# A change to a kernel

A Trainium2 kernel in Tile. Each change is traced through the code before it is run; then its result is given, and at the end why.

## The inputs

From the reference program:

~~~python
D_MODEL = 2048
BATCH = 1
SEQ = 256
DEPTH = 2
N_RET_HEADS = 8
RET_HEAD_DIM = 128
RET_WIDTH = N_RET_HEADS * RET_HEAD_DIM
N_MLA_HEADS = 8
MLA_NOPE_DIM = 128
MLA_ROPE_DIM = 64
MLA_QK_DIM = MLA_NOPE_DIM + MLA_ROPE_DIM
MLA_V_DIM = 128
MLA_Q_RANK = 512
MLA_KV_RANK = 512
MLA_WIDTH = N_MLA_HEADS * MLA_V_DIM
MIX_WIDTH_A = RET_WIDTH + MLA_WIDTH
SPLIT_A = (RET_WIDTH, 2 * RET_WIDTH, 3 * RET_WIDTH,
           3 * RET_WIDTH + MLA_Q_RANK,
           3 * RET_WIDTH + MLA_Q_RANK + MLA_KV_RANK,
           3 * RET_WIDTH + MLA_Q_RANK + MLA_KV_RANK + MLA_ROPE_DIM)
IN_WIDTH_A = SPLIT_A[-1] + MIX_WIDTH_A
CONV_WIDTH = D_MODEL
CONV_KERNEL = 31
IN_WIDTH_C = 3 * CONV_WIDTH
CHUNK = 128
Q_BLOCK = 128
ROPE_BASE = 10000.0
EPS = 1e-6
N_EVEN = (DEPTH + 1) // 2
N_ODD = DEPTH // 2
kernel_name = 'hybrid_retention_mla_conformer'
_drawn_inputs = setup_inputs
def setup_inputs(seed: int = 0) -> dict:
    key = jax.random.key(seed)
    ks = jax.random.split(key, 24)
    f32 = jnp.float32
    def nrm(k, shape, scale):
        return jax.random.normal(k, shape, f32) * scale
    def gain(k, shape):
        return 1.0 + 0.02 * jax.random.normal(k, shape, f32)
    x = jax.random.normal(ks[0], (BATCH, SEQ, D_MODEL), f32)
    offs = jax.random.randint(ks[1], (BATCH, 1), 0, 1024, dtype=jnp.int32)
    positions = offs + jnp.arange(SEQ, dtype=jnp.int32)[None, :]
    E, O = N_EVEN, N_ODD
    return {
        'x': x,
        'positions': positions,
        'a_norm_g': gain(ks[2], (E, D_MODEL)),
        'a_w_in': nrm(ks[3], (E, D_MODEL, IN_WIDTH_A), D_MODEL ** -0.5),
        'a_q_a_norm_g': gain(ks[4], (E, MLA_Q_RANK)),
        'a_w_q_b': nrm(ks[5], (E, MLA_Q_RANK, N_MLA_HEADS * MLA_QK_DIM), MLA_Q_RANK ** -0.5),
        'a_kv_a_norm_g': gain(ks[6], (E, MLA_KV_RANK)),
        'a_w_kv_b': nrm(ks[7], (E, MLA_KV_RANK, N_MLA_HEADS * (MLA_NOPE_DIM + MLA_V_DIM)), MLA_KV_RANK ** -0.5),
        'a_q_norm_g': gain(ks[8], (E, MLA_QK_DIM)),
        'a_k_norm_g': gain(ks[9], (E, MLA_QK_DIM)),
        'a_ret_norm_g': gain(ks[10], (E, RET_WIDTH)),
        'a_w_out': nrm(ks[11], (E, MIX_WIDTH_A, D_MODEL), MIX_WIDTH_A ** -0.5),
        'c_norm_g': gain(ks[12], (O, D_MODEL)),
        'c_w_in': nrm(ks[13], (O, D_MODEL, IN_WIDTH_C), D_MODEL ** -0.5),
        'c_conv_w': nrm(ks[14], (O, CONV_KERNEL, CONV_WIDTH), CONV_KERNEL ** -0.5),
        'c_conv_b': 0.02 * jax.random.normal(ks[15], (O, CONV_WIDTH), f32),
        'c_ln_g': gain(ks[16], (O, CONV_WIDTH)),
        'c_ln_b': 0.02 * jax.random.normal(ks[17], (O, CONV_WIDTH), f32),
        'c_w_out': nrm(ks[18], (O, CONV_WIDTH, D_MODEL), CONV_WIDTH ** -0.5),
    }
def setup_inputs(seed=0):
    import zlib
    import numpy as np
    out = dict(_drawn_inputs(seed))
    spreads = {}
    factors = {'a_norm_g': 3.225,
     'a_q_a_norm_g': 8.0,
     'a_kv_a_norm_g': 8.0,
     'a_q_norm_g': 8.0,
     'a_k_norm_g': 8.0,
     'a_ret_norm_g': 20.629,
     'c_norm_g': 6.096,
     'c_conv_b': 11.728,
     'c_ln_g': 26.868,
     'c_ln_b': 26.642}
    for name, (base, spread) in spreads.items():
        noise = np.random.default_rng([zlib.crc32(name.encode()), seed]).standard_normal(out[name].shape)
        drawn = base * np.exp(spread * noise) if base else spread * noise
        out[name] = __import__('jax').numpy.asarray(drawn.astype(out[name].dtype))
    for name, factor in factors.items():
        out[name] = (out[name] * factor).astype(out[name].dtype)
    return out
~~~

## The kernel

This version passes the check below. Parts that the changes do not touch are left out, as marked.

~~~python
from contextlib import ExitStack
import concourse.bass as bass
import concourse.bacc as bacc
import concourse.tile as tile
from concourse import mybir
F32 = mybir.dt.float32
F32R = mybir.dt.float32r
I32 = mybir.dt.int32
AF = mybir.ActivationFunctionType
ALU = mybir.AluOpType
AX = mybir.AxisListType
PSUM = bass.MemoryType.PSUM
P = 128
T = 256
D = 2048
KT = D // P
EPS = 1e-6
HEADS = 8
RKS = 4
NOPE = 128
ROPE = 64
QK = NOPE + ROPE
# ... lines 23 to 29 stand in the diff
C1 = 6.28125
C2 = 0.0019340515136718750
C3 = TWO_PI - C1 - C2
HALF_PI = 1.5707963267948966
PI_LO = 3.1415925
CA = dict(g=0, invp=16, sgn=17, inv=18)
CA_N = 18 + 32
CB = dict(qa=0, kva=4, ret=8, qn=16, kn=17, cg=18, cb=34, lg=50, lb=66, qr=82, kr=146, cw=210)
CB_1 = 210
CB_N = CB_1 + KT * TAPS
def body(ctx, tc, a):
    nc = tc.nc
    act = nc.scalar.activation
    V = nc.vector
    G = nc.gpsimd
    wpool = ctx.enter_context(tc.tile_pool(name="wpool", bufs=1))
    spool = ctx.enter_context(tc.tile_pool(name="spool", bufs=1))
    cpool = ctx.enter_context(tc.tile_pool(name="cpool", bufs=1))
    tpool = ctx.enter_context(tc.tile_pool(name="tpool", bufs=6))
    mpool = ctx.enter_context(tc.tile_pool(name="mpool", bufs=2))
    psm = ctx.enter_context(tc.tile_pool(name="psm", bufs=4, space=PSUM))
    psx = ctx.enter_context(tc.tile_pool(name="psx", bufs=4, space=PSUM))
    uid = [0]
    def nm(s):
        uid[0] += 1
        return f"{s}_{uid[0]}"
    def slot(i, dt=F32):
        return spool.tile([P, 2048], dt, tag=f"s{i}", name=nm(f"s{i}"))
    def tmp():
        return tpool.tile([P, 512], F32, tag="t", name=nm("t"))
    def small(n=16):
        return mpool.tile([P, n], F32, tag=f"m{n}", name=nm("m"), bufs=12)
    def mmps():
        return psm.tile([P, 512], F32, tag="mm", name=nm("mm"))
    def auxps():
        return psx.tile([P, 512], F32, tag="aux", name=nm("aux"))
    def ts(out, in0, s1, s2, op0, op1, eng=None):
        (eng or V).tensor_scalar(out=out, in0=in0, scalar1=s1, scalar2=s2, op0=op0, op1=op1)
    def tt(out, in0, in1, op, eng=None):
        (eng or V).tensor_tensor(out=out, in0=in0, in1=in1, op=op)
    def stt(out, in0, s, in1, op0, op1):
        V.scalar_tensor_tensor(out=out, in0=in0, scalar=s, in1=in1, op0=op0, op1=op1)
    def two(ap):
        return ap.rearrange("p (a t) -> p a t", a=2)
    def both(ap, n=2):
        return ap.unsqueeze(1).broadcast_to((ap.shape[0], n, ap.shape[1]))
    clock = [0]
    due = []
# ... lines 78 to 83 stand in the diff
            conv_on[0]()
        while True:
            ready = [e for e in due if e[0] <= clock[0] and e[2] is not None]
            if not ready:
                return
# ... lines 89 to 102 stand in the diff
            self.units.append((ap, eng))
            return len(self.units) - 1
        def dma_to(self, u):
            while self.dma_n < min(u + 1, len(self.units)):
# ... lines 107 to 114 stand in the diff
            u, h = divmod(i, 2)
            n = self.units[u][0].shape[1] // 2
            return u, h, n
        def hi_to(self, j):
            while self.hi_n < min(j + 1, 2 * len(self.units)):
                u, h, n = self.part(self.hi_n)
                if h == 0:
                    self.dma_to(u + 2)
                hi = wpool.tile([P, n], F32R, tag="whi", name=nm("whi"), bufs=5)
                act(hi[:, :], self.raw[u][:, h * n:(h + 1) * n], AF.Copy)
                self.hi[self.hi_n] = hi
                self.hi_n += 1
        def lo_to(self, j):
            while self.lo_n < min(j + 1, 2 * len(self.units)):
                u, h, n = self.part(self.lo_n)
                lo = wpool.tile([P, n], F32R, tag="wlo", name=nm("wlo"), bufs=4)
                tt(lo[:, :], self.raw[u][:, h * n:(h + 1) * n], self.hi[self.lo_n][:, :].bitcast(F32),
                   ALU.subtract, self.units[u][1])
                self.lo[self.lo_n] = lo
                self.lo_n += 1
        def half(self, u, h):
# ... lines 136 to 140 left out
    st = Stream()
# ... lines 142 to 144 left out
        mm(ps, lh, rh, start=start, stop=False, skip_group_check=True)
        mm(ps, lh, rl, start=False, stop=False, skip_group_check=True)
        mm(ps, ll, rh, start=False, stop=stop, skip_group_check=True)
    def rs_chain(out, src, dim):
        n = out.shape[1]
        pn = out.shape[0]
        def t():
            return tmp()[:pn, :n] if n > 16 else small()[:pn, :n]
        v = t()
        ts(v, src, 1.0 / dim, EPS, ALU.mult, ALU.add)
        y = t()
        act(y, v, AF.Ln)
        act(y, y, AF.Exp, scale=-0.5)
        q = t()
        stt(q, y, -0.5, y, ALU.mult, ALU.mult)
        tt(q, q, v, ALU.mult)
        stt(out, q, 1.5, y, ALU.add, ALU.mult)
    u_cq = [st.add(a["w_first"][u], V) for u in range(8)]
    u_ckv = [st.add(a["w_in"][i], V) for i in range(4)]
    u_rv = [[st.add(a["w_rv"][2 * c + h], V) for h in range(2)] for c in range(4)]
    u_qk, u_b = {}, {}
    for h in range(HEADS):
        u_qk[h] = [st.add(a["w_in"][4 + 2 * h + i], V) for i in range(2)]
        if h < 7:
            u_b[h] = st.add(a["w_qb"][h] if h < 3 else a["w_kvb"][(2, 3, 0, 1)[h - 3]], V)
    u_gate = [st.add(a["w_in"][20 + i], V) for i in range(16)]
    u_out = [st.add(a["w_out"][i], V) for i in range(16)]
    u_ab = [st.add(a["c_in"][i], G) for i in range(32)]
    u_cg = [st.add(a["c_in"][32 + i], G) for i in range(16)]
    u_co1 = [st.add(a["c_out1"][i], G) for i in range(8)]
    u_co2 = [st.add(a["c_out2"][i], G) for i in range(8)]
    ca = cpool.tile([P, CA_N], F32, name="ca")
    cb = cpool.tile([P, CB_N], F32, name="cb")
    ident = cpool.tile([P, P], F32, name="ident")
    amask = cpool.tile([P, T], F32, name="amask")
    ones = cpool.tile([P, P], F32, name="ones")
    posi = slot(11, I32)
    G.memset(ones[:, :], 1.0)
    nc.sync.dma_start(ca[:, :], a["ca"])
    xr = [slot(0), slot(1)]
    xh = [slot(2, F32R), slot(3, F32R)]
# ... lines 186 to 213 stand in the diff
    def token_cols(dst, acc, dim):
        ps = auxps()
        for t in range(2):
            nc.tensor.matmul(ps[:, t:t + 1], acc[:, t * P:(t + 1) * P], ones[:, 0:1], start=True, stop=True)
        rs_chain(dst, ps[:, 0:2], dim)
    def bcast_rs(dst, acc, dim):
        n = dst.shape[1]
        ps = auxps()
        nc.tensor.matmul(ps[:, :n], ones[:, :], acc, start=True, stop=True)
        rs_chain(dst, ps[:, :n], dim)
    def kgroup(units, ncols, nk, rhs, hook=None):
        banks = [mmps() for _ in range(ncols // 2)]
        total = len(units) * nk
        k = 0
        for u in units:
            for h in range(2):
                hi, lo = st.half(u, h)
                for i in range(nk // 2):
                    if hook:
                        hook(k)
                    for c in range(ncols):
                        o = (i * ncols + c) * P
                        mm3(banks[c // 2][:, (c % 2) * T:(c % 2 + 1) * T],
# ... lines 237 to 239 left out
        return banks
    def col(ps, u, rhs):
        for h in range(2):
            hi, lo = st.half(u, h)
# ... lines 244 to 246 left out
    def pair(us, rhs):
        ps = mmps()
        for c in range(2):
            col(ps[:, c * T:(c + 1) * T], us[c], rhs)
        return ps
    def xrhs(k):
        return kk(xh, k), kk(xl, k)
    ch = slot(7, F32R)
    cl = slot(8, F32R)
    rc = cpool.tile([P, 4], F32, name="rc")
    cosR, sinR = e0[:, 0:T], e0[:, T:2 * T]
    rt = e0[:, 512:1024].rearrange("p (w t s d) -> p w t s d", w=2, t=2, s=2)
    krope = e0[:, 1024:1152].rearrange("p (t d) -> p t d", t=2)
    kbase = e0[:, 1152:1280].rearrange("p (t d) -> p t d", t=2)
    x_split(0)
    st.hi_to(1)
    st.lo_to(1)
    x_split(1)
    st.hi_to(3)
    st.lo_to(2)
    def first_hook(k):
        if k % 2 == 0 and k // 2 + 2 < 8:
            x_split(k // 2 + 2)
    cq = kgroup(u_cq, 4, 2, xrhs, first_hook)
    craw = []
# ... lines 272 to 316 stand in the diff
            g = cb[:, CB["qr"] + 64 * w:CB["qr"] + 64 * w + 64]
            for t in range(2):
                c32, s32 = cos[:, T + 32 * t:T + 32 * t + 32], sin[:, T + 32 * t:T + 32 * t + 32]
# ... lines 320 to 338 stand in the diff
        for uh in range(2):
            for h in range(2):
                hi, lo = st.half(u_rv[c][uh], h)
                for i in range(4):
                    k = uh * 8 + h * 4 + i
                    w = slice(i * RVC, (i + 1) * RVC)
                    rh, rl = xrhs(k)
                    for t in range(2):
                        tk = slice(t * P, (t + 1) * P)
                        mm3(pst[t][:, :RVC], (rh[:, tk], rl[:, tk]), (hi[:, w], lo[:, w]), k == 0, k == KT - 1)
        for t in range(2):
            n = RVC if c < 3 else 208
            act(vret[:, t * 1024 + c * RVC:t * 1024 + c * RVC + n], pst[t][:, 0:n], AF.Copy, scale=Rt[:, t:t + 1])
            if c == 3:
                act(krope[:, t, :], pst[t][:, 208:272], AF.Copy, scale=Rt[:, t:t + 1])
    ksq = cpool.tile([P, 2], F32, name="ksq")
    for t in range(2):
        m = tmp()
        act(m[:, 128:192], krope[:, t, :], AF.Square, accum_out=ksq[:, t:t + 1])
        tt(m[:, 0:64], krope[:, t, :], rt[:, 1, t, 0, :], ALU.mult)
        tt(m[:, 64:96], krope[:, t, 32:64], rt[:, 1, t, 1, 0:32], ALU.mult)
        tt(m[:, 96:128], krope[:, t, 0:32], rt[:, 1, t, 1, 32:64], ALU.mult)
        tt(kbase[:, t, :], m[:, 0:64], m[:, 64:128], ALU.add)
    retn = slot(13)
    ring = slot(1)
    def ret_rope(h, ps):
        m1 = ring[:, (h % 2) * 512:(h % 2) * 512 + 512]
        m2 = tmp()
        tt(two(m1), two(ps[:, :]), both(cosR), ALU.mult)
        tt(two(m2[64:128, :]), two(ps[0:64, :]), both(sinR[0:64, :]), ALU.mult)
        tt(two(m2[0:64, :]), two(ps[64:128, :]), both(sinR[64:128, :]), ALU.mult)
        tt(m1, m1, m2[:, :], ALU.add)
        return m1
    def ret_scores(h, m1):
        sps = auxps()
# ... lines 374 to 376 left out
        tt(s[:, 0:T], sps[:, 0:T], dmask[:, h * T:(h + 1) * T], ALU.mult)
        tt(s[:, T:T + P], sps[:, T:T + P], dmask[:, h * T:h * T + P], ALU.mult)
        later(2, lambda: ret_out(h, s))
    rbank = [None]
    def ret_out(h, s):
        if h % 2 == 0:
            rbank[0] = auxps()
# ... lines 384 to 387 left out
        if h % 2 == 1:
            sqr = tmp()
            act(sqr[:, :], rps[:, :], AF.Square)
            later(1, lambda: ret_norm(h - 1, rps, sqr))
    def ret_norm(h0, rps, sqr):
        rr = tmp()
        bcast_rs(rr[:, :], sqr[:, :], P)
        for i in range(2):
            h = h0 + i
            stt(retn[:, h * T:(h + 1) * T], rps[:, i * T:(i + 1) * T], cb[:, CB["ret"] + h:CB["ret"] + h + 1],
                rr[:, i * T:(i + 1) * T], ALU.mult, ALU.mult)
    vm = slot(11)
    qkr = slot(12)
    qT = slot(14)
    kT = []
    rT = slot(6)
    def bproj(u, base):
        pst = [mmps(), mmps()]
        for h in range(2):
            hi, lo = st.half(u, h)
            for i in range(2):
                k = 2 * h + i
                w = slice(i * 512, (i + 1) * 512)
                for t in range(2):
                    sl = slice(base + k * T + t * P, base + k * T + (t + 1) * P)
                    mm3(pst[t][:, :], (ch[:, sl], cl[:, sl]), (hi[:, w], lo[:, w]), k == 0, k == 3)
        return pst
    def evac_tok(dst, off, pst, which):
        for t in range(2):
            o = t * 1024 + off if which != 2 else t * 512
            r = rc[:, 2 * (which == 1) + t:2 * (which == 1) + t + 1]
# ... lines 419 to 446 stand in the diff
            b3 = m2[:, :].rearrange("p (h d) -> p h d", h=8)
            tt(a3, o3, both(rt[:, 0, t, 0, :], 8), ALU.mult)
# ... lines 449 to 456 stand in the diff
            for t in range(2):
                o = t * 1024 + (2 * hp + i) * P
                nc.tensor.transpose(ps[:, i * T + t * P:i * T + (t + 1) * P], nope[:, o:o + P], ident[:, :])
        act(dst[:, hp * 512:(hp + 1) * 512], ps[:, :], AF.Copy, scale=cb[:, CB["qn"] + which:CB["qn"] + which + 1])
    def transpose_rope(which, pp):
        ps = auxps()
        for i in range(2):
            for t in range(2):
# ... lines 465 to 473 stand in the diff
            later(lag + 2, lambda pp=pp: transpose_rope(which, pp))
    nope = slot(0)
    for h in range(HEADS):
        m1 = ret_rope(h, pair(u_qk[h], xrhs))
        later(4, lambda h=h, m1=m1: ret_scores(h, m1))
        if h < 3:
            pst = bproj(u_b[h], 0)
            if h < 2:
# ... lines 482 to 488 stand in the diff
                evac_tok(vm, (h - 3) * 512, pst, 1)
            else:
                if h == 5:
                    nope = slot(0)
# ... lines 493 to 499 stand in the diff
        sps = auxps()
        rb = (h % 2) * 64
        ro = (h // 2) * T
        qn = qT[:, h * T:(h + 1) * T]
        kn = kT[0][:, h * T:(h + 1) * T]
        qr = rT[rb:rb + 64, ro:ro + T]
        kr = rT[rb:rb + 64, 1024 + ro:1024 + ro + T]
        mm = nc.tensor.matmul
        mm(sps[:, 0:P], qn[:, 0:P], kn[:, 0:P], start=True, stop=False)
        mm(sps[:, 0:P], qr[:, 0:P], kr[:, 0:P], start=False, stop=True)
        mm(sps[:, P:384], qn[:, P:T], kn, start=True, stop=False)
        mm(sps[:, P:384], qr[:, P:T], kr, start=False, stop=True)
        s = asl[0][:, (h % 3) * 384:(h % 3 + 1) * 384]
        mx = small()
        cols = [(0, P), (P, 384)]
        for t in range(2):
            c0, c1 = cols[t]
            V.tensor_tensor_reduce(out=s[:, c0:c1], in0=sps[:, c0:c1], in1=amask[:, T - (c1 - c0):T], scale=1.0, scalar=-3.0e38,
                                   op0=ALU.add, op1=ALU.max, accum_out=mx[:, t:t + 1])
        V.tensor_scalar(out=mx[:, 2:4], in0=mx[:, 0:2], scalar1=-SCALE, scalar2=None, op0=ALU.mult)
        for t in range(2):
            c0, c1 = cols[t]
            act(s[:, c0:c1], s[:, c0:c1], AF.Exp, bias=mx[:, 2 + t:3 + t], scale=SCALE, accum_out=mx[:, 4 + t:5 + t])
        later(1, lambda: att_scale(h, s, mx, cols))
    def att_scale(h, s, mx, cols):
        V.reciprocal(mx[:, 6:8], mx[:, 4:6])
        for t in range(2):
            c0, c1 = cols[t]
            V.tensor_scalar(out=s[:, c0:c1], in0=s[:, c0:c1], scalar1=mx[:, 6 + t:7 + t], scalar2=None, op0=ALU.mult)
        later(2, lambda: att_transpose(h, s))
    def att_transpose(h, s):
        pt = auxps()
        for i in range(3):
            nc.tensor.transpose(pt[:, i * P:(i + 1) * P], s[:, i * P:(i + 1) * P], ident[:, :])
        pT = asl[0][:, 1152 + (h % 2) * 384:1152 + (h % 2 + 1) * 384]
        act(pT, pt[:, 0:384], AF.Copy)
        later(1, lambda: att_out(h, pT))
    def att_out(h, pT):
        ops = auxps()
        nc.tensor.matmul(ops[:, 0:T], vm[:, h * P:(h + 1) * P], pT[:, 0:T], start=True, stop=False)
        nc.tensor.matmul(ops[:, P:T], vm[:, 1024 + h * P:1024 + (h + 1) * P], pT[:, T:384], start=False, stop=True)
# ... lines 541 to 586 stand in the diff
    yl = [slot(4, F32R), slot(5, F32R)]
    nh = [slot(6, F32R), slot(1, F32R)]
    nl = []
    e1 = cpool.tile([P, 1280], F32, tag="e", name="e1")
    acc = e1[:, 0:512]
    R1 = cpool.tile([P, T], F32, tag="R", name="R1")
    def cg(k):
        return cb[:, CB["cg"] + k:CB["cg"] + k + 1]
    for j in range(8):
        ps = pair(u_out[2 * j:2 * j + 2], mrhs)
        o = (j % 4) * 512
        xs = x1[j // 4][:, o:o + 512]
        tt(xs, ps[:, :], xs, ALU.add)
        for i in range(2):
            k = 2 * j + i
            act(kk(yh, k), kk(x1, k), AF.Copy, scale=cg(k))
            stt(kk(yl, k), kk(x1, k), cg(k), kk(yh, k).bitcast(F32), ALU.mult, ALU.subtract)
        if j == 0:
            act(acc, xs, AF.Square)
        else:
            m = tmp()
            act(m[:, :], xs, AF.Square)
            tt(acc, acc, m[:, :], ALU.add)
    tt(acc[:, 0:T], acc[:, 0:T], acc[:, T:512], ALU.add)
# ... lines 611 to 625 stand in the diff
        return kk(nh, k), kk(nl, k)
    UP = TAPS - 1 + T
    upt = [slot(13), slot(9), slot(10)]
    def upad(c, lo, n):
        o = (c % 7) * UP + lo
        return upt[c // 7][:, o:o + n]
# ... lines 632 to 647 stand in the diff
    def ds(q):
# ... lines 649 to 673 stand in the diff
        tt(s2[:, 0:T], s2[:, 0:T], s2[:, T:512], ALU.add)
        later(2, norm_conv)
    def norm_conv():
        lps = auxps()
        nc.tensor.matmul(lps[:, 0:T], ones[:, :], s1[:, 0:T], start=True, stop=True)
        nc.tensor.matmul(lps[:, T:512], ones[:, :], s2[:, 0:T], start=True, stop=True)
        mu = tmp()
        V.tensor_scalar(out=mu[:, 0:T], in0=lps[:, 0:T], scalar1=1.0 / D, scalar2=None, op0=ALU.mult)
        m = tmp()
        tt(m[:, 0:T], mu[:, 0:T], mu[:, 0:T], ALU.mult)
        stt(m[:, 0:T], m[:, 0:T], -float(D), lps[:, T:512], ALU.mult, ALU.add)
        ls = cpool.tile([P, T], F32, tag="R", name="ls")
        rs_chain(ls[:, :], m[:, 0:T], D)
        zh.extend([slot(4, F32R), slot(5, F32R)])
        zl.extend([slot(9, F32R), slot(10, F32R)])
        for j in range(8):
            z_todo.append(lambda j=j: z_pair(j, mu, ls))
        z_run()
    gates = [0]
    z_todo = []
    def z_run():
        while z_todo and 8 - len(z_todo) < gates[0]:
            z_todo.pop(0)()
    def z_pair(j, mu, ls):
        o = (j % 4) * 512
        d = ds(j)
        tt(two(d), two(d), both(mu[:, 0:T]), ALU.subtract)
        tt(two(d), two(d), both(ls[:, :]), ALU.mult)
        for i in range(2):
            k = 2 * j + i
            act(kk(dd, k), kk(dd, k), AF.Silu, bias=cb[:, CB["lb"] + k:CB["lb"] + k + 1],
                scale=cb[:, CB["lg"] + k:CB["lg"] + k + 1])
# ... lines 706 to 725 stand in the diff
        act(sg[:, T:512], sg[:, T:512], AF.Sigmoid)
        tt(upad(c, TAPS - 1, T), sg[:, 0:T], sg[:, T:512], ALU.mult)
        conv_add(c)
    def glu(c, ps):
        sg = tmp()
        act(sg[:, 0:T], ps[:, T:512], AF.Sigmoid)
        def f():
            tt(upad(c, TAPS - 1, T), ps[:, 0:T], sg[:, 0:T], ALU.mult)
# ... lines 734 to 756 stand in the diff
    for j in range(8):
        ps = pair(u_cg[2 * j:2 * j + 2], nrhs)
        o = (j % 4) * 512
# ... lines 760 to 768 stand in the diff
        for i in range(n):
            w = 512 // n
            o = (j % 4) * 512 + i * w
            xs = x1[j // 4][:, o:o + w]
            tt(xs, ps[:, i * w:(i + 1) * w], xs, ALU.add)
            nc.sync.dma_start(a["out"][:, j * 512 + i * w:j * 512 + (i + 1) * w], xs)
    banks = kgroup(u_co1, 8, 2, zrhs)
    for j in range(4):
        store(j, banks[j], 1)
    for c in range(8):
        ps = mmps()
        col(ps[:, 0:T], u_co2[c], zrhs)
        xs = x1[1][:, c * T:(c + 1) * T]
        tt(xs, ps[:, 0:T], xs, ALU.add)
        nc.sync.dma_start(a["out"][:, 2048 + c * T:2048 + (c + 1) * T], xs)
def layout(i):
    import numpy as np
    f = np.float32
    A = lambda n: np.asarray(i[n])
    o = {}
# ... lines 789 to 801 left out
    pos = A("positions")[0]
    o["pos"] = np.concatenate([np.broadcast_to(pos[None, :], (P, T)), pos.reshape(2, P).T], 1)
    w = A("a_w_in")[0]
    rq, rk, rv, cq, ckv, kr, gate = np.split(w, [1024, 2048, 3072, 3584, 4096, 4160], axis=1)
    o["w_first"] = kmaj(cq, 2)
    qk = np.stack([rq.reshape(D, HEADS, P), rk.reshape(D, HEADS, P)], 2).reshape(D, -1)
    o["w_in"] = colt(np.concatenate([ckv, qk, gate], 1))
    o["w_rv"] = chunks(np.concatenate([rv, kr], 1), RVC).reshape(4, P, 2, -1).transpose(0, 2, 1, 3).reshape(8, P, -1)
    qb = A("a_w_q_b")[0].reshape(512, HEADS, QK)
    qb = np.concatenate([qb[:, :, :NOPE].reshape(512, -1), qb[:, :, NOPE:].reshape(512, -1)], 1)
    o["w_qb"] = chunks(qb, 512).reshape(3, P, -1)
    kvb = A("a_w_kv_b")[0].reshape(512, HEADS, 2 * P)
# ... lines 814 to 817 left out
    ca_, cb_, cg_ = np.split(cw, 3, axis=1)
# ... lines 819 to 832 left out
    cwt = A("c_conv_w")[0].T.reshape(KT, P, TAPS).transpose(1, 0, 2).reshape(P, -1)
    o["cb"] = np.concatenate([feat(A("a_q_a_norm_g")[0]), feat(A("a_kv_a_norm_g")[0]), feat(A("a_ret_norm_g")[0]),
                              qn[:P, None], kn[:P, None], feat(A("c_norm_g")[0]), feat(A("c_conv_b")[0]),
                              feat(A("c_ln_g")[0]), feat(A("c_ln_b")[0]), rows(qn[P:]), rows(kn[P:]), cwt], 1)
    o["ident"] = np.eye(P, dtype=f)
    tri = np.where(np.arange(P)[None, :] <= np.arange(P)[:, None], 0.0, -1e30).astype(f)
    o["amask"] = np.concatenate([np.zeros((P, P), f), tri], 1)
    lg = np.log1p(-(2.0 ** (-5.0 - np.arange(HEADS))))
    rel = (np.arange(T)[None, :] - np.arange(P)[:, None]).astype(np.float64)
    dm = np.where(rel >= 0, np.exp(lg[:, None, None] * np.maximum(rel, 0.0)[None]), 0.0) * P ** -0.5
    o["dmask"] = dm.transpose(1, 0, 2).reshape(P, -1).astype(f)
# ... lines 844 to 863 left out
~~~

## The check

Each version is built for the chip and then run in the instruction-level simulator with its race detector on. The run must end, and the outputs must be finite and agree with the reference within bounds. A version can fail by a data race, a semaphore race, a deadlock, NaN or inf, wrong values, a read of memory that it has not written, or a refusal by the build. The simulator fills memory that was never written with NaN and refuses most reads of bytes that still belong to an earlier tile. Tile gives a tile its slot at its first write; tiles of one tag take their slots in the order in which the code first writes them, while other ready work may be reordered; a deadlock over slots is found when the kernel is built. The race detector takes semaphore waits and drains, with what follows from them, as order. Queue order serves between TensorE's matmuls and transposes, except in the row-tile case below; on another engine it does not order a compute instruction's write after an earlier compute instruction's read, whatever the distance. It also counts as data races, when nothing orders them, two engines on one PSUM bank and 32-partition quadrant, reads included; two matmuls from different row tiles of one tiling mode into one bank and quadrant; and two Pool instructions in which different Q7 cores both read or both write the same 16 partitions, the cores being counted from each operand's start partition. A wait on an engine's compute instruction covers its earlier compute instructions. Most reads of SBUF or PSUM bytes last written under another tensor's name are refused, padding included.

## Change 1, to the kernel above

~~~diff
--- before.py
+++ after.py
@@ -23,7 +23,8 @@
 SCALE = QK ** -0.5
 TAPS = 31
 RVC = 272
-TAP_RATE = 6.4
+TAP_US = 0.4
+TICK_US = 2.6
 ENG = {mybir.EngineType.PE, mybir.EngineType.Activation, mybir.EngineType.DVE}
 MAGIC = 12582912.0
 TWO_PI = 6.283185307179586
@@ -78,6 +79,7 @@
     def later(n, fn):
         due.append((clock[0] + n, len(due), fn))
     conv_on = [None]
+    lanes = [[], []]
     def tick():
         clock[0] += 1
         if conv_on[0]:
@@ -89,14 +91,18 @@
             e = min(ready, key=lambda e: e[:2])
             due[e[1]] = (e[0], e[1], None)
             e[2]()
+    def seq(start, steps, per=1):
+        for i, f in enumerate(steps):
+            later(start + i // per, f)
     def flush():
-        while any(e[2] is not None for e in due):
+        while any(e[2] is not None for e in due) or any(lanes):
             tick()
     class Stream:
         def __init__(self):
             self.units = []
             self.raw = {}
             self.hi = {}
+            self.before = {}
             self.lo = {}
             self.dma_n = self.hi_n = self.lo_n = 0
         def add(self, ap, eng):
@@ -107,8 +113,14 @@
                 i = self.dma_n
                 ap = self.units[i][0]
                 n = ap.shape[1]
+                for f in self.before.get(i, ()):
+                    f()
                 r = wpool.tile([P, n], F32, tag="raw", name=nm("raw"), bufs=3)
-                nc.sync.dma_start(r[:, :], ap)
+                if i == 0:
+                    nc.sync.dma_start(r[:, 0:n // 2], ap[:, 0:n // 2])
+                    nc.sync.dma_start(r[:, n // 2:n], ap[:, n // 2:n])
+                else:
+                    nc.sync.dma_start(r[:, :], ap)
                 self.raw[i] = r
                 self.dma_n += 1
         def part(self, i):
@@ -186,28 +198,42 @@
     xl = [slot(4, F32R), slot(5, F32R)]
     def kk(tiles, k):
         return tiles[k // 8][:, (k % 8) * T:(k % 8 + 1) * T]
+    dmask = slot(10)
+    def x_load(q):
+        nc.sync.dma_start(xr[q // 4][:, (q % 4) * 512:(q % 4 + 1) * 512], a["x"][:, q * 512:(q + 1) * 512])
+    def consts(what):
+        if what == 0:
+            nc.sync.dma_start(posi[:, 0:T + 2], a["pos"])
+            nc.sync.dma_start(cb[:, 0:CB_1], a["cb"][:, 0:CB_1])
+        elif what == 1:
+            nc.sync.dma_start(dmask[:, :], a["dmask"])
+        elif what == 2:
+            nc.sync.dma_start(ident[:, :], a["ident"])
+            nc.sync.dma_start(amask[:, :], a["amask"])
+        else:
+            nc.sync.dma_start(cb[:, CB_1:CB_N], a["cb"][:, CB_1:CB_N])
     for q in range(8):
-        nc.sync.dma_start(xr[q // 4][:, (q % 4) * 512:(q % 4 + 1) * 512], a["x"][:, q * 512:(q + 1) * 512])
-        if 0 < q < 4:
-            st.dma_to(q - 1)
-    dmask = slot(10)
-    G.dma_start(posi[:, 0:T + 2], a["pos"])
-    G.dma_start(cb[:, 0:CB_1], a["cb"][:, 0:CB_1])
+        st.before[u_cq[q]] = [lambda q=q: x_load(q)]
+    st.before[u_ckv[0]] = [lambda: consts(0)]
+    st.before[u_rv[2][0]] = [lambda: consts(1)]
+    st.before[u_rv[3][0]] = [lambda: consts(2)]
+    st.before[u_rv[3][1]] = [lambda: consts(3)]
+    nc.scalar.preload_act_table_set("silu_and_others")
+    sq = slot(6)
     def x_split(q):
+        st.dma_to(q)
         for k in range(2 * q, 2 * q + 2):
             g = ca[:, k:k + 1]
             act(kk(xh, k), kk(xr, k), AF.Copy, scale=g)
             stt(kk(xl, k), kk(xr, k), g, kk(xh, k).bitcast(F32), ALU.mult, ALU.subtract)
-    sq = slot(6)
-    for q in range(8):
         xq = xr[q // 4][:, (q % 4) * 512:(q % 4 + 1) * 512]
         if q == 0:
             tt(sq[:, 0:512], xq, xq, ALU.mult, G)
         else:
             tt(sq[:, 512:1024], xq, xq, ALU.mult, G)
             tt(sq[:, 0:512], sq[:, 0:512], sq[:, 512:1024], ALU.add, G)
-    tt(sq[:, 0:256], sq[:, 0:256], sq[:, 256:512], ALU.add, G)
-    G.dma_start(ident[:, :], a["ident"])
+        if q == 7:
+            tt(sq[:, 0:256], sq[:, 0:256], sq[:, 256:512], ALU.add, G)
     R = cpool.tile([P, T], F32, tag="R", name="R")
     e0 = cpool.tile([P, 1280], F32, tag="e", name="e0")
     Rt = cpool.tile([P, 2], F32, name="Rt")
@@ -272,45 +298,57 @@
     def latent(banks, which):
         base = 1024 * which
         c = craw[0]
-        for b in range(2):
-            tt(two(c[:, base + 512 * b:base + 512 * b + 512]), two(banks[b][:, :]), both(R[:, :]), ALU.mult)
-        s = tmp()
-        s2 = tmp()
-        act(s[:, :], c[:, base:base + 512], AF.Square)
-        act(s2[:, :], c[:, base + 512:base + 1024], AF.Square)
-        tt(s[:, :], s[:, :], s2[:, :], ALU.add)
-        tt(s[:, 0:T], s[:, 0:T], s[:, T:512], ALU.add)
-        later(3, lambda: token_cols(rc[:, 2 * which:2 * which + 2], s, 512))
-        for i in range(4):
+        sums = []
+        def scale():
+            for b in range(2):
+                tt(two(c[:, base + 512 * b:base + 512 * b + 512]), two(banks[b][:, :]), both(R[:, :]), ALU.mult)
+        def squares():
+            s = tmp()
+            s2 = tmp()
+            act(s[:, :], c[:, base:base + 512], AF.Square)
+            act(s2[:, :], c[:, base + 512:base + 1024], AF.Square)
+            sums.extend([s, s2])
+        def add():
+            s, s2 = sums
+            tt(s[:, :], s[:, :], s2[:, :], ALU.add)
+            tt(s[:, 0:T], s[:, 0:T], s[:, T:512], ALU.add)
+        def split(i):
             g = cb[:, CB["qa"] + 4 * which + i:CB["qa"] + 4 * which + i + 1]
             sl = slice(base + i * T, base + (i + 1) * T)
             act(ch[:, sl], c[:, sl], AF.Copy, scale=g)
             stt(cl[:, sl], c[:, sl], g, ch[:, sl].bitcast(F32), ALU.mult, ALU.subtract)
-    def angles():
-        ang = slot(13)
+        steps = [scale, squares, add] + [lambda i=i: (split(i), split(i + 1)) for i in (0, 2)]
+        seq(0, steps)
+        later(6, lambda: token_cols(rc[:, 2 * which:2 * which + 2], sums[0], 512))
+    NA = T + 64
+    ang = slot(13)
+    n_ = ang[:, 2 * NA:4 * NA]
+    red = ang[:, 4 * NA:6 * NA]
+    def angle_a():
         posf = tmp()
         V.tensor_copy(posf[:, 0:T + 2], posi[:, 0:T + 2])
         V.tensor_scalar(out=ang[:, 0:T], in0=posf[:, 0:T], scalar1=ca[:, CA["invp"]:CA["invp"] + 1], scalar2=None, op0=ALU.mult)
         for t in range(2):
             V.tensor_scalar(out=ang[:, T + 32 * t:T + 32 * t + 32], in0=ca[:, CA["inv"]:CA["inv"] + 32],
                             scalar1=posf[:, T + t:T + t + 1], scalar2=None, op0=ALU.mult)
-        NA = T + 64
-        n_ = ang[:, 2 * NA:4 * NA]
-        red = ang[:, 4 * NA:6 * NA]
+    def angle_b():
         ts(n_[:, 0:NA], ang[:, 0:NA], 1.0 / TWO_PI, MAGIC, ALU.mult, ALU.add)
         ts(n_[:, NA:2 * NA], ang[:, 0:NA], 1.0 / TWO_PI, 0.25, ALU.mult, ALU.add)
         V.tensor_scalar(out=n_[:, NA:2 * NA], in0=n_[:, NA:2 * NA], scalar1=MAGIC, scalar2=None, op0=ALU.add)
         V.tensor_scalar(out=n_, in0=n_, scalar1=MAGIC, scalar2=None, op0=ALU.subtract)
+    def angle_c():
         for i in range(2):
             stt(red[:, i * NA:(i + 1) * NA], n_[:, i * NA:(i + 1) * NA], -C1, ang[:, 0:NA], ALU.mult, ALU.add)
+    def angle_d():
         stt(red, n_, -C2, red, ALU.mult, ALU.add)
         stt(red, n_, -C3, red, ALU.mult, ALU.add)
+    def angle_e():
         V.tensor_scalar(out=red[:, NA:2 * NA], in0=red[:, NA:2 * NA], scalar1=HALF_PI, scalar2=None, op0=ALU.add)
         ts(red, red, PI_LO, -PI_LO, ALU.min, ALU.max)
         act(red, red, AF.Sin)
         nc.scalar.preload_act_table_set("natural_log_exp_and_others")
-        return red[:, 0:NA], red[:, NA:2 * NA]
-    def rope_tables(sin, cos):
+    sin, cos = red[:, 0:NA], red[:, NA:2 * NA]
+    def rope_tables():
         tt(cosR, cos[:, 0:T], R[:, :], ALU.mult)
         stt(sinR, sin[:, 0:T], ca[:, CA["sgn"]:CA["sgn"] + 1], R[:, :], ALU.mult, ALU.mult)
         for w in range(2):
@@ -320,19 +358,16 @@
                 tt(two(rt[:, w, t, 0, :]), two(g), both(c32), ALU.mult)
                 stt(rt[:, w, t, 1, 0:32], g[:, 32:64], -1.0, s32, ALU.mult, ALU.mult)
                 tt(rt[:, w, t, 1, 32:64], g[:, 0:32], s32, ALU.mult)
-    sincos = angles()
     def norm_x():
         bcast_rs(R[:, :], sq[:, 0:T], D)
         token_cols(Rt[:, :], sq, D)
         craw.append(slot(6))
         latent(cq, 0)
-        rope_tables(*sincos)
     later(2, norm_x)
+    seq(12, [angle_a, angle_b, angle_c, angle_d, angle_e])
+    later(19, rope_tables)
     ckv = [pair(u_ckv[0:2], xrhs), pair(u_ckv[2:4], xrhs)]
     latent(ckv, 1)
-    G.dma_start(dmask[:, :], a["dmask"])
-    G.dma_start(amask[:, :], a["amask"])
-    G.dma_start(cb[:, CB_1:CB_N], a["cb"][:, CB_1:CB_N])
     vret = slot(9)
     for c in range(4):
         pst = [mmps(), mmps()]
@@ -419,28 +454,35 @@
             act(dst[:, o:o + 512], pst[t][:, :], AF.Copy, scale=r)
     def head_norm(which, t, nope):
         n0 = nope[:, t * 1024:(t + 1) * 1024]
+        out = qkr[:, 1024 * which + t * 512:1024 * which + (t + 1) * 512]
+        o3 = out.rearrange("p (h d) -> p h d", h=8)
         ssum = small()
-        for b in range(2):
-            m = tmp()
-            act(m[:, :], n0[:, b * 512:(b + 1) * 512], AF.Square)
-            V.tensor_reduce(out=ssum[:, 4 * b:4 * b + 4], in_=m[:, :].rearrange("p (h d) -> p h d", h=4), axis=AX.X, op=ALU.add)
-        if which == 0:
-            m = tmp()
-            act(m[:, :], qkr[:, t * 512:(t + 1) * 512], AF.Square)
-            V.tensor_reduce(out=ssum[:, 8:16], in_=m[:, :].rearrange("p (h d) -> p h d", h=8), axis=AX.X, op=ALU.add)
-            tt(ssum[:, 0:8], ssum[:, 0:8], ssum[:, 8:16], ALU.add)
-        else:
-            V.tensor_scalar(out=ssum[:, 0:8], in0=ssum[:, 0:8], scalar1=ksq[:, t:t + 1], scalar2=None, op0=ALU.add)
         r = small()
-        rs_chain(r[:, 0:8], ssum[:, 0:8], QK)
         def per_head(ap, n):
             return ap.unsqueeze(2).broadcast_to((P, 8, n))
-        n3 = n0.rearrange("p (h d) -> p h d", h=8)
-        tt(n3, n3, per_head(r[:, 0:8], NOPE), ALU.mult)
-        out = qkr[:, 1024 * which + t * 512:1024 * which + (t + 1) * 512]
-        o3 = out.rearrange("p (h d) -> p h d", h=8)
-        if which == 0:
-            tt(o3, o3, per_head(r[:, 0:8], ROPE), ALU.mult)
+        def sums():
+            for b in range(2):
+                m = tmp()
+                act(m[:, :], n0[:, b * 512:(b + 1) * 512], AF.Square)
+                V.tensor_reduce(out=ssum[:, 4 * b:4 * b + 4], in_=m[:, :].rearrange("p (h d) -> p h d", h=4), axis=AX.X, op=ALU.add)
+            if which == 0:
+                m = tmp()
+                act(m[:, :], out, AF.Square)
+                V.tensor_reduce(out=ssum[:, 8:16], in_=m[:, :].rearrange("p (h d) -> p h d", h=8), axis=AX.X, op=ALU.add)
+        def chain():
+            if which == 0:
+                tt(ssum[:, 0:8], ssum[:, 0:8], ssum[:, 8:16], ALU.add)
+            else:
+                V.tensor_scalar(out=ssum[:, 0:8], in0=ssum[:, 0:8], scalar1=ksq[:, t:t + 1], scalar2=None, op0=ALU.add)
+            rs_chain(r[:, 0:8], ssum[:, 0:8], QK)
+        def scale():
+            n3 = n0.rearrange("p (h d) -> p h d", h=8)
+            tt(n3, n3, per_head(r[:, 0:8], NOPE), ALU.mult)
+            if which == 0:
+                tt(o3, o3, per_head(r[:, 0:8], ROPE), ALU.mult)
+            else:
+                tt(o3, both(kbase[:, t, :], 8), per_head(r[:, 0:8], ROPE), ALU.mult)
+        def rotate():
             m1 = tmp()
             m2 = tmp()
             a3 = m1[:, :].rearrange("p (h d) -> p h d", h=8)
@@ -449,8 +491,7 @@
             tt(b3[:, :, 0:32], o3[:, :, 32:64], both(rt[:, 0, t, 1, 0:32], 8), ALU.mult)
             tt(b3[:, :, 32:64], o3[:, :, 0:32], both(rt[:, 0, t, 1, 32:64], 8), ALU.mult)
             tt(out, m1[:, :], m2[:, :], ALU.add)
-        else:
-            tt(o3, both(kbase[:, t, :], 8), per_head(r[:, 0:8], ROPE), ALU.mult)
+        return [sums, chain, scale] + ([rotate] if which == 0 else [])
     def transpose_nope(which, dst, nope, hp):
         ps = auxps()
         for i in range(2):
@@ -465,9 +506,10 @@
                 o = 1024 * which + t * 512 + (2 * pp + i) * P
                 nc.tensor.transpose(ps[:, i * T + t * P:i * T + (t + 1) * P], qkr[:, o:o + P], ident[:, :])
         act(rT[:, 1024 * which + pp * 512:1024 * which + (pp + 1) * 512], ps[:, :], AF.Copy)
-    def heads_to_features(which, dst, nope, lag):
-        for t in range(2):
-            head_norm(which, t, nope)
+    def heads_to_features(which, dst, nope):
+        steps = [f for t in range(2) for f in head_norm(which, t, nope)]
+        seq(1, steps)
+        lag = 2 + len(steps)
         for hp in range(4):
             later(lag + hp // 2, lambda hp=hp: transpose_nope(which, dst, nope, hp))
         for pp in range(2):
@@ -482,7 +524,7 @@
                 evac_tok(nope, h * 512, pst, 0)
             else:
                 evac_tok(qkr, 0, pst, 2)
-                heads_to_features(0, qT, nope, 5)
+                heads_to_features(0, qT, nope)
         elif h < 7:
             pst = bproj(u_b[h], 1024)
             if h < 5:
@@ -493,7 +535,7 @@
                 evac_tok(nope, (h - 5) * 512, pst, 1)
                 if h == 6:
                     kT.append(slot(7))
-                    heads_to_features(1, kT[0], nope, 5)
+                    heads_to_features(1, kT[0], nope)
     att = []
     asl = []
     def att_scores(h):
@@ -541,46 +583,53 @@
         if h == 0:
             att.append(slot(1))
         act(att[0][:, h * T:(h + 1) * T], ops[:, 0:T], AF.Copy)
+    ATT0 = 8
+    LAST = ATT0 + 2 * HEADS - 1
     def att_start():
         asl.append(slot(10))
         for h in range(HEADS):
             later(2 * h, lambda h=h: att_scores(h))
+        later(2 * HEADS - 1, mix_start)
         later(2 * HEADS + 3, att_end)
     gt = [slot(0), slot(8)]
     mh, ml, x1 = [], [], []
-    ready = [0, False]
+    state = dict(gates=0, limit=0, mixed=0)
+    def mix_start():
+        mh.append(slot(9, F32R))
+        ml.append(slot(12, F32R))
+        nc.scalar.preload_act_table_set("silu_and_others")
+        state["limit"] = 4
+        mix_next()
     def att_end():
-        mh.extend([slot(9, F32R), slot(10, F32R)])
-        ml.extend([slot(12, F32R), slot(7, F32R)])
+        mh.append(slot(10, F32R))
+        ml.append(slot(7, F32R))
         x1.extend([slot(14), slot(11)])
         for i in range(2):
             G.dma_start(x1[i][:, :], a["x"][:, i * 2048:(i + 1) * 2048])
-        nc.scalar.preload_act_table_set("silu_and_others")
-        ready[1] = True
-        mix_to(ready[0])
-    mixed = [0]
-    def mix_to(n):
-        while mixed[0] < n:
-            j = mixed[0]
-            mixed[0] += 1
-            src = retn if j < 4 else att[0]
-            o = (j % 4) * 512
-            m = tmp()
-            g = gt[j // 4][:, o:o + 512]
-            act(g, g, AF.Silu)
-            tt(m[:, :], src[:, o:o + 512], g, ALU.mult)
-            act(mh[j // 4][:, o:o + 512], m[:, :], AF.Copy)
-            tt(ml[j // 4][:, o:o + 512], m[:, :], mh[j // 4][:, o:o + 512].bitcast(F32), ALU.subtract)
-    later(7, att_start)
+        state["limit"] = 8
+    def mix_next():
+        j = state["mixed"]
+        if j < min(state["limit"], state["gates"]):
+            state["mixed"] += 1
+            mix(j)
+        if state["mixed"] < 8:
+            later(1, mix_next)
+    def mix(j):
+        src = retn if j < 4 else att[0]
+        o = (j % 4) * 512
+        m = tmp()
+        g = gt[j // 4][:, o:o + 512]
+        act(g, g, AF.Silu)
+        tt(m[:, :], src[:, o:o + 512], g, ALU.mult)
+        act(mh[j // 4][:, o:o + 512], m[:, :], AF.Copy)
+        tt(ml[j // 4][:, o:o + 512], m[:, :], mh[j // 4][:, o:o + 512].bitcast(F32), ALU.subtract)
+    later(ATT0, att_start)
     for j in range(8):
         ps = pair(u_gate[2 * j:2 * j + 2], xrhs)
         o = (j % 4) * 512
         tt(two(gt[j // 4][:, o:o + 512]), two(ps[:, :]), both(R[:, :]), ALU.mult)
-        ready[0] = j + 1
-        if ready[1]:
-            mix_to(j + 1)
+        state["gates"] = j + 1
     flush()
-    mix_to(8)
     def mrhs(k):
         return kk(mh, k), kk(ml, k)
     yh = [slot(2, F32R), slot(3, F32R)]
@@ -611,15 +660,17 @@
     def norm_x1():
         bcast_rs(R1[:, :], acc[:, 0:T], D)
         nl.extend([slot(12, F32R), slot(7, F32R)])
-        for j in range(8):
-            o = (j % 4) * 512
-            m = tmp()
-            tt(two(m[:, :]), two(x1[j // 4][:, o:o + 512]), both(R1[:, :]), ALU.mult)
-            for i in range(2):
-                k = 2 * j + i
-                mk = m[:, i * T:(i + 1) * T]
-                act(kk(nh, k), mk, AF.Copy, scale=cg(k))
-                stt(kk(nl, k), mk, cg(k), kk(nh, k).bitcast(F32), ALU.mult, ALU.subtract)
+        seq(1, [lambda j=j: norm_split(j) for j in range(8)], 2)
+    def norm_split(j):
+        o = (j % 4) * 512
+        m = tmp()
+        tt(two(m[:, :]), two(x1[j // 4][:, o:o + 512]), both(R1[:, :]), ALU.mult)
+        for i in range(2):
+            k = 2 * j + i
+            mk = m[:, i * T:(i + 1) * T]
+            act(kk(nh, k), mk, AF.Copy, scale=cg(k))
+            stt(kk(nl, k), mk, cg(k), kk(nh, k).bitcast(F32), ALU.mult, ALU.subtract)
+        spend(1.42)
     def yrhs(k):
         return kk(yh, k), kk(yl, k)
     def nrhs(k):
@@ -632,16 +683,32 @@
     for c in range(16):
         G.memset(upad(c, 0, TAPS - 1), 0.0)
     dd = [slot(0), slot(8)]
-    ops_q = []
-    def conv_ops(c, ps, o):
-        d = ps[:, o:o + T]
+    accs = {}
+    budget = [0.0]
+    def spend(us):
+        budget[0] -= us
+    def conv_ops(c):
+        p, i = divmod(c, 2)
         w = CB["cw"] + c * TAPS
+        def d():
+            return accs[p][:, i * T:(i + 1) * T]
         def init():
-            act(d, upad(c, TAPS - 1, T), AF.Identity, bias=cb[:, CB["cb"] + c:CB["cb"] + c + 1],
+            act(d(), upad(c, TAPS - 1, T), AF.Identity, bias=cb[:, CB["cb"] + c:CB["cb"] + c + 1],
                 scale=cb[:, w + TAPS - 1:w + TAPS])
         def tap(i):
-            return lambda: stt(d, upad(c, i, T), cb[:, w + i:w + i + 1], d, ALU.mult, ALU.add)
-        return [init] + [tap(i) for i in range(TAPS - 1)]
+            return lambda: stt(d(), upad(c, i, T), cb[:, w + i:w + i + 1], d(), ALU.mult, ALU.add)
+        return [init] + [tap(i) for i in range(TAPS - 1)] + ([lambda: conv_fin(p)] if i else [])
+    turn = [0]
+    def drain():
+        while budget[0] > 0 and any(lanes):
+            k = turn[0] if lanes[turn[0]] else 1 - turn[0]
+            turn[0] = 1 - k
+            op = lanes[k].pop(0)
+            op()
+            spend(TAP_US)
+    def pace():
+        budget[0] = min(budget[0] + TICK_US, TICK_US)
+        drain()
     K = e1[:, 1024:1280]
     s1 = e1[:, 0:512]
     s2 = e1[:, 512:1024]
@@ -649,25 +716,34 @@
         return dd[q // 4][:, (q % 4) * 512:(q % 4) * 512 + 512]
     def centre(q, src):
         tt(two(ds(q)), two(src), both(K), ALU.subtract)
+        spend(0.62)
+        later(2, lambda: centre_sq(q))
+    def centre_sq(q):
         if q == 0:
-            V.tensor_copy(s1, ds(q))
             act(s2, ds(q), AF.Square)
+            later(1, lambda: V.tensor_copy(s1, ds(q)))
         else:
             m = tmp()
             act(m[:, :], ds(q), AF.Square)
-            tt(s1, s1, ds(q), ALU.add)
-            tt(s2, s2, m[:, :], ALU.add)
+            later(1, lambda: centre_add(q, m))
+    def centre_add(q, m):
+        tt(s1, s1, ds(q), ALU.add)
+        tt(s2, s2, m[:, :], ALU.add)
+        spend(1.24)
+        if q == 7:
+            norm_sums()
     def shift():
         m = tmp()
         tt(m[:, :], ds(0), ds(1), ALU.add)
         tt(m[:, 0:T], m[:, 0:T], m[:, T:512], ALU.add)
+        spend(0.97)
         def f():
             kps = auxps()
             nc.tensor.matmul(kps[:, 0:T], ones[:, :], m[:, 0:T], start=True, stop=True)
             V.tensor_scalar(out=K, in0=kps[:, 0:T], scalar1=1.0 / 512, scalar2=None, op0=ALU.mult)
             centre(0, ds(0))
             centre(1, ds(1))
-        later(2, f)
+        later(3, f)
     zh, zl = [], []
     def norm_sums():
         tt(s1[:, 0:T], s1[:, 0:T], s1[:, T:512], ALU.add)
@@ -706,20 +782,14 @@
         tt(d, d, cgt[j // 4][:, o:o + 512], ALU.mult)
         act(zh[j // 4][:, o:o + 512], d, AF.Copy)
         tt(zl[j // 4][:, o:o + 512], d, zh[j // 4][:, o:o + 512].bitcast(F32), ALU.subtract)
-    def conv_fin(p, ps):
-        def f():
-            if p < 2:
-                act(ds(p), ps[:, :], AF.Copy)
-                if p == 1:
-                    shift()
-            else:
-                centre(p, ps[:, :])
-                if p == 7:
-                    later(0, norm_sums)
-        return f
-    def drain(n):
-        for _ in range(min(n, len(ops_q))):
-            ops_q.pop(0)()
+    def conv_fin(p):
+        ps = accs[p]
+        if p < 2:
+            later(1, lambda: act(ds(p), ps[:, :], AF.Copy))
+            if p == 1:
+                later(2, shift)
+        else:
+            centre(p, ps[:, :])
     def glu_late(c, ps):
         sg = tmp()
         tt(two(sg[:, :]), two(ps[:, :]), both(R1[:, :]), ALU.mult)
@@ -734,23 +804,16 @@
             conv_add(c)
         later(1, f)
     def conv_add(c):
-        if c % 2 == 1:
-            cps = auxps()
-            for z in zip(conv_ops(c - 1, cps, 0), conv_ops(c, cps, T)):
-                ops_q.extend(z)
-            ops_q.append(conv_fin(c // 2, cps))
+        if c % 2 == 0:
+            accs[c // 2] = auxps()
+        lanes[c % 2].extend(conv_ops(c))
+        spend(0.36)
     later(2, norm_x1)
-    owed = [0.0]
-    def pace():
-        owed[0] = owed[0] + TAP_RATE if ops_q else 0.0
-        n = int(owed[0])
-        owed[0] -= n
-        drain(n)
     conv_on[0] = pace
     for c in range(16):
         ps = pair(u_ab[2 * c:2 * c + 2], yrhs if c < 2 else nrhs)
         if c < 2:
-            later(2, lambda c=c, ps=ps: glu_late(c, ps))
+            later(2 - c, lambda c=c, ps=ps: glu_late(c, ps))
         else:
             glu(c, ps)
     cgt = [slot(2), slot(3)]
@@ -760,9 +823,8 @@
         act(cgt[j // 4][:, o:o + 512], ps[:, :], AF.Silu)
         gates[0] = j + 1
         z_run()
+    flush()
     conv_on[0] = None
-    drain(len(ops_q))
-    flush()
     def zrhs(k):
         return kk(zh, k), kk(zl, k)
     def store(j, ps, n):
~~~

### Trace

**1. Hunks in order.** Tap constants become time-based. `lanes`, `seq`, a longer `flush`, and `before` callbacks in `dma_to` arrive; unit 0 loads in two DMAs. posi, cb, dmask, ident and amask loads move onto the sync queue, and these and the x loads go before chosen units; `sq` sums move into `x_split`. `latent`, angles and `rope_tables` become timed steps (slots 6, 13, tag "t", `e0`). `head_norm` becomes steps, with a new lag (slots 0, 12). Mix starts in two parts (slots 9, 12, then 10, 7). `norm_x1` is split. Convolution runs in two lanes on "aux" banks; centring is staged; the final flush replaces the drain.

**2. Clock.** The body of `half` (136 to 140) is left out. The constants (`TICK_US = 2.6`; 24 matmuls of 256 columns for a `col` half) suggest one tick per half. Times below use that: 4 per `pair`, 2 per `bproj`, 16 for `cq`. It is a reading, not a printed fact.

**3. Are x and raw written before they are read?** `x_split(0)` calls `st.dma_to(0)`, which runs `x_load(0)` and then the two halves of raw 0. `st.hi_to(1)` reaches `self.dma_to(u + 2)`, hence raw 1 and 2 and x 1 and 2. `st.lo_to(1)` then finishes raw 0, so raw 3, requested by `hi_to(3)`, takes a slot whose readers are all coded. In the hook at k=2m, unit m, `x_split(m+2)` asks for `dma_to(m+2)`, which unit m's hi already asked for. The last is k=10, q=7; `sq` is folded there, and `norm_x` comes after `kgroup`. `ca` is loaded before any of it.

**4. Constants.** posi and cb's first part come before unit 8, which is fetched while unit 6 is converted; the first cb read is `split` after `norm_x`. dmask goes before unit 16, ident and amask before 18, the taps before 19. All three units belong to the value loop, which precedes every `ret_scores`, transpose and tap. posi is int32 as laid out, so no cast falls on the sync queue.

**5. Angles and slot 13.** With C the end of `cq`: `norm_x` at C+2, its latent steps C+2 to C+6, `token_cols` C+8. `ckv` ends at C+8; its latent steps run C+9 to C+12, `token_cols` at C+14. Angles run C+12 to C+16, `rope_tables` C+19. The value loop ends at C+24, and only then do `ksq`'s block and `ret_rope` read `rt` and `cosR`. Retn, the next slot(13) tile, is written by `ret_norm`, later still. posi's last read, C+12, precedes vm in slot 11. The mm banks of `cq` are read by `scale` at C+2, before the value loop needs them.
Tag "t" carries s for five ticks while few others are taken; six buffers suffice.

**6. Head steps.** Query features: end of h=2 is C+42; eight steps to C+50, nope transposes at C+52 and C+53, rope at C+54. The new `nope = slot(0)` is written at C+60. Key features: end of h=6 is X=C+66; six steps to X+6, `lag` 8, transposes at X+8 and X+9, rope X+10. `att_start` is at X+4+8=X+12, so `kT` and `rT` are coded before `att_scores(0)`.

**7. Does gt overtake nope?** Gate 0 ends at X+8, and `tt(two(gt[j // 4][:, o:o + 512]), ...)` first writes gt[0], slot 0, while `transpose_nope` for hp 2 and 3 is coded at X+9 and still reads nope in that slot. Is that a cycle? The release of nope hangs on all its accessors, so the gt write must wait for those transposes. They need nope, `ident` and an aux bank, and ACT empties them into `kT`; none needs gt[0]. Gate 0's mm bank is held meanwhile, out of four, and so is the VectorE work coded after the gt write; work on other engines may go ahead. A delay, not a cycle.

**8. Mix.** With A=X+12: `att_scores(7)` A+14, scale A+15, transpose A+17, `att_out(7)` A+18, `att_end` A+19. `mix_start` at A+15 takes slots 9 (vret, last read by `ret_out` near X+10) and 12 (qkr, last read X+10). `state["limit"] = 4` keeps it on retn and gt[0]. `att_end` takes 10, 7, 14 and 11 after their last attention reads. At A+19 it has the lower index than the re-queued `mix_next`, so mh[1] exists before `mix(4)`. Re-queueing stops at 8, so `flush` covers `mix(7)`.

**9. norm_split before nrhs.** With Z the start of the ab loop: `norm_x1` Z+2, splits Z+3 to Z+6; c=2, the first `nrhs`, starts after Z+8. `glu_late(0)` at Z+6 and `glu_late(1)` at Z+9 follow R1; so even channel 0 creates `accs[0]` before channel 1 needs it.

**10. Can `conv_fin(p)` run before the even channel is done?** Fin sits 32nd in the odd lane; the even lane has 31 entries per pair and is filled first. While both lanes hold work `turn` alternates; odd runs alone only when even has done all it was given. Starting odd first: odd's 31st, even's 31st, fin. So even is complete. Closure names: `tap(i)` shadows its own i only, and the comprehension's i does not escape, so `d()` uses the parity.

**11. Is K written before `centre(2)`?** `shift` is two ticks after fin(1), f three more: five. Odd alone would take 32 entries at 6.5 a tick, about five ticks, so this is close if even were empty. Running it: channel 0 enters at Z+6, 1 at Z+9, 2 at Z+13, 3 at Z+17. By Z+17 even has about 42 done, odd 25. Fin(0) falls near Z+20, fin(1) near Z+30. Even then holds the rest of channel 4 plus channel 6, added at Z+29, so odd gets about 3.2 a tick and fin(2) lands near Z+40 against f at Z+35. ds(1) is copied one tick before `shift`. `s1` is copied by an entry queued before `centre_add(1)`, so the sums start defined.

**12. Banks and engines.** Even leads odd by about 17 entries, so two or at most three accumulators are live; kps fits in four aux banks. ACT's `init` and DVE's taps share one tile and bank, which Tile orders. The Trainium skill's PSUM page allows one PSUM tensor input per VectorE instruction; each `stt` has upad in SBUF and d in PSUM, within that rule.

**13. Ending.** `flush` now precedes `conv_on[0] = None` and counts `lanes`, so `pace` empties them. Only `centre_add(7)` calls `norm_sums`, after the other sums. `norm_conv` reuses slots 9 and 10, whose taps are all coded, and `z_run`, also called after each gate, finds eight gates in the end.

**14. Weighing.** No certain fault was found. The riskiest accesses are the nope transposes coded after gt[0]'s write, closed by the release depending on all accessors without a cycle, and `centre(2)` against K, closed by the backlog count. Both rest on the tick reading of step 2. The forecast is a pass.

Verdict before the run: it passes the check (chance of passing: 83 in 100).

### Result

The version passed the check.

## Why change 1 passed

A near version read memory that it had not written, or went out of bounds:

~~~text
RuntimeError: Attempt to read data for sbuf tensor s10_511_3825 (id: 429) accessed memory that's potentially conflicting with
  - s10_419_3056 (line 58, 
~~~

From that version to this one:

~~~diff
--- before.py
+++ after.py
@@ -613,5 +613,5 @@
             state["mixed"] += 1
             mix(j)
-        if j < 7:
+        if state["mixed"] < 8:
             later(1, mix_next)
     def mix(j):
~~~

The easiest place to break is the tail of the mix. `mix_next` reads `j = state["mixed"]`, mixes only if `j < min(state["limit"], state["gates"])`, and must queue itself again while work remains.

Take step 2's reading of one tick per half, with X the end of h=6. Gates 6 and 7 then end at X+32 and X+36. `att_end` lifts the limit to 8 at X+31. The mixes run from `mix(0)` at X+27 to `mix(6)` at X+33. At X+34 j is 7 while `state["gates"]` is still 7, so nothing is mixed. `if state["mixed"] < 8:` still queues another try, and `flush()` runs ticks while any entry is due, so `mix(7)` is coded before `mrhs` is used.

The near version had `if j < 7:`. An idle call with j equal to 7 ended the chain, and `mix(7)` never ran. Columns 1536 to 2047 of `mh[1]` and `ml[1]` then stayed unwritten, and `mrhs(14)` and `mrhs(15)` read them.

The message fits. The `s10` tensor being read is likely `mh[1]`, and the older `s10` tile likely `asl[0]`, whose columns reach 1920. The deciding rule, from the check, refuses most reads of bytes that still belong to an earlier tile.

On a chip. No chip run of this version is shown, and a pass in the simulator leaves that open.

The trace in hindsight. Step 8 holds the deciding reason: "Re-queueing stops at 8, so `flush` covers `mix(7)`". It closes the real risk, but without running the idle call at X+34, where mixed and gates are both 7. Step 14 ranked the nope transposes and K against `centre(2)` as the riskiest places; the near run shows the mix tail was one that really breaks.

Step 2 rested on left-out lines. The near failure is consistent with its reading of one tick per half, since gate 7 then arrives after the seventh mix. The pass settles the open doubts of steps 7 and 11: gt[0] caused no slot deadlock, and K was ready in time.

To carry over. When a loop becomes a callback that queues itself, run the call that finds its input not ready: the condition for queueing again must test work left, not assume that the call has done the index read at entry.
